# A change to a kernel

A Trainium2 kernel in Tile for eight cores. Each change is traced through the code before it is run; then its result is given, and at the end why.

## The inputs

From the reference program:

~~~python
D_MODEL = 1024
BATCH = 1
SEQ = 256
DEPTH = 1
HEAD_DIM = 64
MOBA_HEADS = D_MODEL // 128
MOBA_WIDTH = MOBA_HEADS * HEAD_DIM
DIFF_HEADS = D_MODEL // 256
DIFF_QK_WIDTH = DIFF_HEADS * 2 * HEAD_DIM
DIFF_VDIM = 2 * HEAD_DIM
DIFF_WIDTH = DIFF_HEADS * DIFF_VDIM
MIX_WIDTH = MOBA_WIDTH + DIFF_WIDTH
IN_WIDTH = 4 * MOBA_WIDTH + 2 * DIFF_QK_WIDTH + 2 * DIFF_WIDTH
MOBA_BLOCK = 256
MOBA_TOPK = 3
MOBA_QCHUNK = 32
DIFF_QBLOCK = 128
NORM_EPS = 1e-6
NEG_INF = -1e30
kernel_name = "hymba_moba_diffattn_alibi_block"
_drawn_inputs = setup_float32
def setup_float32(seed: int = 0) -> dict:
    key = jax.random.key(0)
    ks = jax.random.split(key, 13)
    f32 = jnp.float32
    nrm = lambda k, shape: jax.random.normal(k, shape, dtype=f32)
    return {
        "x": nrm(ks[0], (BATCH, SEQ, D_MODEL)),
        "norm_g": 1.0 + 0.02 * nrm(ks[1], (DEPTH, D_MODEL)),
        "w_in": nrm(ks[2], (DEPTH, D_MODEL, IN_WIDTH)) * D_MODEL ** -0.5,
        "moba_q_norm": 1.0 + 0.02 * nrm(ks[3], (DEPTH, HEAD_DIM)),
        "moba_k_norm": 1.0 + 0.02 * nrm(ks[4], (DEPTH, HEAD_DIM)),
        "diff_q_norm": 1.0 + 0.02 * nrm(ks[5], (DEPTH, HEAD_DIM)),
        "diff_k_norm": 1.0 + 0.02 * nrm(ks[6], (DEPTH, HEAD_DIM)),
        "lambda_q1": 0.1 * nrm(ks[7], (DEPTH, HEAD_DIM)),
        "lambda_k1": 0.1 * nrm(ks[8], (DEPTH, HEAD_DIM)),
        "lambda_q2": 0.1 * nrm(ks[9], (DEPTH, HEAD_DIM)),
        "lambda_k2": 0.1 * nrm(ks[10], (DEPTH, HEAD_DIM)),
        "diff_subln": 1.0 + 0.02 * nrm(ks[11], (DEPTH, DIFF_VDIM)),
        "w_out": nrm(ks[12], (DEPTH, MIX_WIDTH, D_MODEL)) * MIX_WIDTH ** -0.5,
    }
def setup_float32(seed=0):
    import zlib
    import numpy as np
    out = dict(_drawn_inputs(seed))
    spreads = {}
    factors = {'norm_g': 4.009,
     'moba_q_norm': 8.0,
     'moba_k_norm': 8.0,
     'diff_q_norm': 8.0,
     'diff_k_norm': 8.0,
     'lambda_q1': 25.992,
     'lambda_k1': 40.624,
     'lambda_q2': 21.78,
     'lambda_k2': 32.977,
     'diff_subln': 24.467}
    for name, (base, spread) in spreads.items():
        noise = np.random.default_rng([zlib.crc32(name.encode()), seed]).standard_normal(out[name].shape)
        drawn = base * np.exp(spread * noise) if base else spread * noise
        out[name] = __import__('jax').numpy.asarray(drawn.astype(out[name].dtype))
    for name, factor in factors.items():
        out[name] = (out[name] * factor).astype(out[name].dtype)
    return out
def setup_inputs():
    return {k: jnp.asarray(v).astype(jnp.bfloat16) for k, v in setup_float32(0).items()}
~~~

## The kernel

This version passes the check below.

~~~python
import numpy as np
import concourse.bass as bass
from concourse import mybir
BF = mybir.dt.bfloat16
F16 = mybir.dt.float16
F32 = mybir.dt.float32
F32R = mybir.dt.float32r
ALU = mybir.AluOpType
ACT = mybir.ActivationFunctionType
AX = mybir.AxisListType
ET = mybir.EngineType
GROUPS = [list(range(8))]
EPS = 1e-6
LAMBDA_INIT = 0.2
NEG = -1e30
WS = 16.0
def input_shard_spec():
    return {
        "w_in": (None, None, "core_a"),
        "w_out": (None, None, ("core_a", "core_b", "hbm")),
    }
def _core_table():
    rows = np.zeros((8, 128, 8), np.float32)
    for i in range(8):
        f, j = divmod(i, 4)
        if f == 0:
            s0, s1 = 2.0 ** -(2 * j + 1), 2.0 ** -(2 * j + 2)
        else:
            s0 = s1 = 2.0 ** (-2.0 * (j + 1))
        rows[i, :, 0] = f
        rows[i, :, 1] = 1 - f
        rows[i, :, 2] = s0
        rows[i, :, 3] = s1
        rows[i, :, 4] = f / 128.0
        rows[i, :, 5] = f * EPS + (1 - f)
    return rows
def kernel(tc, ins, outs):
    nc = tc.nc
    table = nc.inline_tensor(_core_table(), name="core_table")
    with (
        tc.sbuf_pool(name="sb", bufs=1) as sb,
        tc.psum_pool(name="ps", bufs=1) as ps,
        tc.manual_schedule(engines={ET.PE, ET.Activation, ET.DVE, ET.SP, ET.Pool}),
    ):
        _body(tc, nc, ins, outs, table, sb, ps)
def _body(tc, nc, ins, outs, table, sb, ps):
    x, w_in, w_out, out = ins["x"], ins["w_in"], ins["w_out"], outs[0]
    V, S, P, T = nc.vector, nc.scalar, nc.gpsimd, nc.tensor
    S.preload_act_table_set("natural_log_exp_and_others")
    x_sb = sb.tile([128, 2, 1024], BF, name="x_sb")
    for t in range(2):
        nc.sync.dma_start(out=x_sb[:, t, :], in_=x[0, t * 128:(t + 1) * 128, :])
    g8 = sb.tile([128, 8], BF, name="g8")
    nc.sync.dma_start(out=g8[:], in_=ins["norm_g"][0].rearrange("(p c) -> p c", c=8))
    lamv = sb.tile([128, 4, 64], BF, name="lamv")
    pid_a = S.partition_id()
    j_a = S.snap(pid_a % 4)
    pid_s = nc.sync.partition_id()
    j_s = nc.sync.snap(pid_s % 4)
    wv = w_in[0].rearrange("(p c) (s j e) -> p c s j e", c=8, s=4, j=4)
    wqk = sb.tile([128, 2, 8, 128], BF, name="wqk")
    wvg = sb.tile([128, 2, 8, 128], BF, name="wvg")
    def load_w(eng, j, s, dst, a=0, b=8):
        eng.dma_start(out=dst[:, a:b, :], in_=wv[:, a:b, s, bass.ds(j, 1), :].rearrange("p c o e -> p c (o e)"))
    for a in (0, 4):
        load_w(S, j_a, 1, wqk[:, 1, :, :], a, a + 4)
    for a in (0, 4):
        load_w(nc.sync, j_s, 0, wqk[:, 0, :, :], a, a + 4)
    ct = sb.tile([128, 8], F32, name="ct")
    nc.sync.dma_start(out=ct[:], in_=table[bass.ds(pid_s, 1), :, :].rearrange("o p k -> (o p) k"))
    for r, nm_ in enumerate(("lambda_q1", "lambda_k1", "lambda_q2", "lambda_k2")):
        nc.sync.dma_start(out=lamv[:, r, :], in_=ins[nm_][:, :].to_broadcast([128, 64]))
    load_w(nc.sync, j_s, 2, wvg[:, 0, :, :])
    load_w(nc.sync, j_s, 3, wvg[:, 1, :, :])
    wo = sb.tile([128, 8, 128], BF, name="wo")
    nc.sync.dma_start(out=wo[:], in_=w_out[0].rearrange("(r p) e -> p r e", p=128))
    zero = sb.tile([128, 128], BF, name="zero")
    V.memset(zero[:], 0.0)
    zwide = sb.tile([128, 512], BF, name="zwide")
    P.memset(zwide[:], 0.0)
    blk = sb.tile([128, 128], BF, name="blk")
    V.memset(blk[:], 0.0)
    V.memset(blk[0:64, 0:64], 1.0)
    V.memset(blk[64:128, 64:128], 1.0)
    one1 = sb.tile([128, 128], BF, name="one1")
    V.memset(one1[:], 1.0)
    ones = sb.tile([128, 128], BF, name="ones")
    V.memset(ones[:], 1.0)
    pid_v = V.partition_id()
    ident = sb.tile([128, 128], F16, name="ident")
    P.memset(ident[:], 1.0)
    P.affine_select(out=ident[:], in_=ident[:], pattern=[[-1, 128]], compare_op=ALU.is_equal, fill=0.0, base=0, channel_multiplier=1)
    identb = sb.tile([128, 128], BF, name="identb")
    V.tensor_copy(identb[:], ident[:])
    rows = sb.tile([5, 128], BF, name="rows")
    for r, nm_ in enumerate(("moba_q_norm", "moba_k_norm", "diff_q_norm", "diff_k_norm")):
        P.dma_start(out=rows[r:r + 1, :].rearrange("o (h d) -> o h d", h=2), in_=ins[nm_][:, :].unsqueeze(1).to_broadcast([1, 2, 64]))
    P.dma_start(out=rows[4:5, :], in_=ins["diff_subln"][:, :])
    dist = sb.tile([128, 256], F32, name="dist")
    P.iota(dist[:], pattern=[[1, 256]], base=-128, channel_multiplier=-1, allow_small_or_imprecise_dtypes=True)
    P.affine_select(out=dist[:, 128:256], in_=dist[:, 128:256], pattern=[[-1, 128]], compare_op=ALU.is_ge, fill=NEG, base=0, channel_multiplier=1)
    bias = sb.tile([128, 2, 256], BF, name="bias")
    lj = sb.tile([128, 2, 64], F32, name="lj")
    ld = sb.tile([128, 2], F32, name="ld")
    le = sb.tile([128, 2], F32, name="le")
    nl1 = sb.tile([128, 1], F32, name="nl1")
    lv = lamv[:].rearrange("p (h o) d -> p h o d", o=2)
    warm_ps = ps.tile([128, 128], F32, name="warm_ps", tag="E")
    def warm(n):
        for _ in range(n):
            T.matmul(warm_ps[:], zero[:], zero[:], start=True, stop=True)
    warm(34)
    sp = sb.tile([128, 2, 2], F32, name="sp")
    ms = sb.tile([128, 2], F32, name="ms")
    me = sb.tile([128, 2], F32, name="me")
    junk = sb.tile([128, 2, 1024], BF, name="junk")
    rstd = sb.tile([128, 2], F32, name="rstd")
    epsd = sb.tile([128, 2, 128], BF, name="epsd")
    xT = sb.tile([128, 8, 256], BF, name="xT")
    xg = sb.tile([128, 8, 256], BF, name="xg")
    xa_ps = [ps.tile([128, 4, 128], BF, name=f"xa_ps{t}", tag=f"A{t}") for t in range(2)]
    xb_ps = [ps.tile([128, 4, 128], BF, name=f"xb_ps{t}", tag=f"B{t}") for t in range(2)]
    g8f = sb.tile([128, 8], F32, name="g8f")
    g8w = sb.tile([128, 8], F32, name="g8w")
    wqkg = sb.tile([128, 2, 8, 128], F16, name="wqkg")
    TS = (slice(0, 128), slice(128, 256))
    CUT = 512
    def sumsq_act(t):
        S.activation(junk[:, t, 0:CUT], x_sb[:, t, 0:CUT], ACT.Square, accum_out=sp[:, t, 0:1])
    def sumsq_dve(t):
        V.scalar_tensor_tensor(out=junk[:, t, CUT:1024], in0=x_sb[:, t, CUT:1024], scalar=1.0, in1=x_sb[:, t, CUT:1024],
                               op0=ALU.mult, op1=ALU.mult, accum_out=sp[:, t, 1:2])
    def x_transpose(t):
        xv = x_sb[:, t, :].rearrange("p (d c) -> p c d", c=8)
        for c in range(8):
            T.transpose((xa_ps if c < 4 else xb_ps)[t][:, c % 4, :], xv[:, c, :], identb[:])
    def w_act(s, c):
        S.activation(wqkg[:, s, c, :], wqk[:, s, c, :], ACT.Copy, scale=g8w[:, c:c + 1])
    def w_dve(s, c):
        V.tensor_scalar(out=wqkg[:, s, c, :], in0=wqk[:, s, c, :], scalar1=g8w[:, c:c + 1], scalar2=None, op0=ALU.mult)
    def w_pool(s, c):
        P.tensor_scalar(out=wqkg[:, s, c, :], in0=wqk[:, s, c, :], scalar1=g8w[:, c:c + 1], scalar2=1.0, op0=ALU.mult, op1=ALU.mult)
    def xg_act(c):
        S.activation(xg[:, c, :], xT[:, c, :], ACT.Copy, scale=g8f[:, c:c + 1])
    def xg_dve(c):
        V.tensor_scalar(out=xg[:, c, :], in0=xT[:, c, :], scalar1=g8f[:, c:c + 1], scalar2=None, op0=ALU.mult)
    def xg_pool(c):
        P.tensor_scalar(out=xg[:, c, :], in0=xT[:, c, :], scalar1=g8f[:, c:c + 1], scalar2=1.0, op0=ALU.mult, op1=ALU.mult)
    x_transpose(0)
    x_transpose(1)
    sumsq_act(0)
    sumsq_dve(0)
    S.copy(xT[:, 0:4, TS[0]], xa_ps[0][:])
    V.tensor_copy(xT[:, 4:8, TS[0]], xb_ps[0][:])
    V.tensor_scalar(out=g8w[:], in0=g8[:], scalar1=WS, scalar2=None, op0=ALU.mult)
    S.copy(xT[:, 0:4, TS[1]], xa_ps[1][:])
    sumsq_dve(1)
    V.tensor_copy(xT[:, 4:8, TS[1]], xb_ps[1][:])
    sumsq_act(1)
    w_pool(1, 0)
    w_pool(1, 1)
    w_dve(1, 2)
    w_dve(1, 3)
    w_pool(1, 4)
    w_act(1, 7)
    w_dve(1, 5)
    w_dve(1, 6)
    V.tensor_tensor(out=ms[:], in0=sp[:, :, 0], in1=sp[:, :, 1], op=ALU.add)
    V.tensor_scalar(out=ms[:], in0=ms[:], scalar1=1.0 / 1024.0, scalar2=EPS, op0=ALU.mult, op1=ALU.add)
    V.tensor_scalar(out=me[:], in0=ms[:], scalar1=64.0 * EPS * WS * WS, scalar2=None, op0=ALU.mult)
    for t in range(2):
        V.tensor_scalar(out=epsd[:, t, :], in0=identb[:], scalar1=me[:, t:t + 1], scalar2=None, op0=ALU.mult)
    V.tensor_copy(g8f[:], g8[:])
    w_pool(0, 0)
    w_act(0, 1)
    w_dve(0, 2)
    w_dve(0, 3)
    small_ps = ps.tile([128, 5], F32, name="small_ps", tag="W")
    k_ps = ps.tile([128, 256], F32, name="k_ps", tag="C")
    q_ps = [ps.tile([128, 128], F32, name=f"q_ps{t}", tag=f"B{t}") for t in range(2)]
    ss_ps = ps.tile([128, 384], F32, name="ss_ps", tag="A0")
    ssq1_ps = ps.tile([128, 128], F32, name="ssq1_ps", tag="D")
    ssk, ssq = ss_ps[:, 0:256], (ss_ps[:, 256:384], ssq1_ps[:])
    KORDER = (0, 1, 2, 3, 4, 7, 5, 6)
    QORDER = (0, 1, 2, 3, 4, 5, 6, 7)
    def proj_q(t, a, b):
        for c in QORDER[a:b]:
            T.matmul(q_ps[t][:], wqkg[:, 0, c, :], xT[:, c, TS[t]], start=(c == QORDER[0]), stop=(c == QORDER[-1]))
    def add_eps(dst, src):
        T.matmul(dst, one1[:], src, start=True, stop=False)
    s_ps = [[None, None], [None, None]]
    p_sb = [sb.tile([128, 2, 128 * (t + 1)], F16, name=f"p_sb{t}") for t in range(2)]
    v_ps = ps.tile([128, 2, 128], F32, name="v_ps", tag="E")
    def score_bias(t, c):
        s_ps[t][c] = ps.tile([128, 128 * (t + 1)], F32, name=f"s_ps{t}{c}", tag=("A1", "D", "W", "A0")[2 * t + c])
        T.matmul(s_ps[t][c][:], ident[:], bias[:, c, 128 - t * 128:256], start=True, stop=False)
    def score(t, c):
        kn = 128 * (t + 1)
        T.matmul(s_ps[t][c][:], qT[c * 64:(c + 1) * 64, TS[t]], kT[c * 64:(c + 1) * 64, 0:kn], start=False, stop=True)
    XORDER = (0, 1, 5, 7, 2, 3, 4, 6)
    def proj_v(t):
        for c in XORDER:
            T.matmul(v_ps[:, t, :], xg[:, c, TS[t]], wvg[:, 0, c, :], start=(c == XORDER[0]), stop=(c == XORDER[-1]))
    cols = sb.tile([128, 5], F32, name="cols")
    gains = sb.tile([128, 4], F32, name="gains")
    gqk = sb.tile([128, 1], F32, name="gqk")
    hgain = sb.tile([128, 1], F32, name="hgain")
    sq = sb.tile([128, 2, 256], BF, name="sq")
    rs = sb.tile([128, 2, 256], F32, name="rs")
    kT = sb.tile([128, 256], F16, name="kT")
    qT = sb.tile([128, 256], F16, name="qT")
    nlam = sb.tile([128, 1], F32, name="nlam")
    inv = sb.tile([128, 1], F32, name="inv")
    al = sb.tile([128, 2], F32, name="al")
    oeps = sb.tile([128, 1], F32, name="oeps")
    identa = sb.tile([128, 2, 128], F16, name="identa")
    for c in KORDER:
        T.matmul(k_ps[:], wqkg[:, 1, c, :], xT[:, c, :], start=(c == KORDER[0]), stop=(c == KORDER[-1]))
    S.activation(sq[:, 1, :], k_ps[:], ACT.Square)
    add_eps(ssk, epsd[:])
    proj_q(0, 0, 4)
    proj_q(1, 0, 4)
    T.matmul(ssk, blk[:], sq[:, 1, :], start=False, stop=True)
    T.matmul(small_ps[:, 0:5], rows[:, :], ident[0:5, 0:5], start=True, stop=True)
    w_pool(0, 4)
    w_act(0, 5)
    w_dve(0, 6)
    w_dve(0, 7)
    proj_q(0, 4, 8)
    add_eps(ssq1_ps[:], epsd[:, 1, :])
    proj_q(1, 4, 8)
    add_eps(ssq[0], epsd[:, 0, :])
    S.activation(rs[:, 1, :], ssk, ACT.Ln, scale=1.0 / 64.0)
    S.activation(sq[:, 0, TS[0]], q_ps[0][:], ACT.Square)
    S.activation(sq[:, 0, TS[1]], q_ps[1][:], ACT.Square)
    S.activation(rs[:, 1, :], rs[:, 1, :], ACT.Exp, scale=-0.5)
    for t in range(2):
        T.matmul(ssq[t], blk[:], sq[:, 0, TS[t]], start=False, stop=True)
        S.activation(rs[:, 0, TS[t]], ssq[t], ACT.Ln)
    for t in range(2):
        S.activation(rs[:, 0, TS[t]], rs[:, 0, TS[t]], ACT.Exp, scale=-0.5)
    for c in range(2):
        P.tensor_scalar(out=bias[:, c, :], in0=dist[:], scalar1=ct[:, 2 + c:3 + c], scalar2=1.0, op0=ALU.mult, op1=ALU.mult)
    V.tensor_copy(cols[:], small_ps[:, 0:5])
    V.tensor_tensor(out=gains[:, 0:1], in0=cols[:, 0:1], in1=cols[:, 1:2], op=ALU.mult)
    V.tensor_tensor(out=gains[:, 1:2], in0=cols[:, 2:3], in1=cols[:, 3:4], op=ALU.mult)
    V.tensor_tensor(out=gains[:, 0:1], in0=gains[:, 0:1], in1=ct[:, 1:2], op=ALU.mult)
    V.scalar_tensor_tensor(out=gqk[:], in0=gains[:, 1:2], scalar=ct[:, 0:1], in1=gains[:, 0:1], op0=ALU.mult, op1=ALU.add)
    V.tensor_tensor(out=lj[:], in0=lv[:, :, 0, :], in1=lv[:, :, 1, :], op=ALU.mult)
    V.reduce_sum(ld[:], lj[:], axis=AX.X)
    xg_dve(0)
    xg_dve(1)
    for c in (2, 3, 4, 6):
        xg_pool(c)
    for t, c in ((0, 0), (1, 0), (0, 1), (1, 1)):
        score_bias(t, c)
    V.scalar_tensor_tensor(out=kT[:], in0=k_ps[:], scalar=gqk[:, 0:1], in1=rs[:, 1, :], op0=ALU.mult, op1=ALU.mult)
    for t in range(2):
        V.tensor_tensor(out=qT[:, TS[t]], in0=q_ps[t][:], in1=rs[:, 0, TS[t]], op=ALU.mult)
    for t, c in ((0, 0), (0, 1), (1, 0), (1, 1)):
        score(t, c)
    S.activation(le[:], ld[:], ACT.Exp)
    S.activation(rstd[:], ms[:], ACT.Ln)
    S.activation(rstd[:], rstd[:], ACT.Exp, scale=-0.5)
    xg_dve(5)
    xg_dve(7)
    def component_weights():
        V.tensor_scalar(out=nl1[:], in0=le[:, 1:2], scalar1=le[:, 0:1], scalar2=-LAMBDA_INIT, op0=ALU.subtract, op1=ALU.add)
        V.tensor_tensor(out=nlam[:], in0=nl1[:], in1=ct[:, 0:1], op=ALU.mult)
        V.tensor_scalar(out=inv[:], in0=nlam[:], scalar1=-1.0, scalar2=1.0, op0=ALU.mult, op1=ALU.max)
        V.tensor_tensor(out=inv[:], in0=inv[:], in1=nlam[:], op=ALU.max)
        V.reciprocal(al[:, 0:1], inv[:])
        V.scalar_tensor_tensor(out=al[:, 1:2], in0=nlam[:], scalar=al[:, 0:1], in1=ct[:, 1:2], op0=ALU.mult, op1=ALU.add)
        for c in range(2):
            P.tensor_scalar(out=identa[:, c, :], in0=ident[:], scalar1=al[:, c:c + 1], scalar2=1.0, op0=ALU.mult, op1=ALU.mult)
        P.tensor_tensor(out=oeps[:], in0=al[:, 0:1], in1=al[:, 0:1], op=ALU.mult)
        P.tensor_tensor(out=oeps[:], in0=oeps[:], in1=ct[:, 5:6], op=ALU.mult)
    def late_gains():
        V.tensor_scalar(out=gains[:, 2:3], in0=cols[:, 4:5], scalar1=ct[:, 0:1], scalar2=(1.0 - LAMBDA_INIT), op0=ALU.mult, op1=ALU.mult)
        V.tensor_tensor(out=hgain[:], in0=gains[:, 2:3], in1=ct[:, 1:2], op=ALU.add)
        V.tensor_scalar(out=ones[:], in0=ones[:], scalar1=ct[:, 4:5], scalar2=None, op0=ALU.mult)
    rd = sb.tile([128, 2, 128], F32, name="rd")
    onef = sb.tile([128, 128], F32, name="onef")
    rb_ps = ps.tile([128, 256], F32, name="rb_ps", tag="B0")
    rb = sb.tile([128, 256], F32, name="rb")
    P.memset(onef[:], 1.0)
    vs = sb.tile([128, 2, 2, 128], BF, name="vs")
    def v_copies():
        for t in range(2):
            for h in range(2):
                hs = slice(64 * h, 64 * h + 64)
                S.activation(vs[:, h, t, hs], v_ps[:, t, hs], ACT.Copy, scale=rstd[:, t:t + 1])
            for h in range(2):
                hs = slice(64 * h, 64 * h + 64)
                P.tensor_scalar(out=vs[:, 1 - h, t, hs], in0=vs[:, h, t, hs], scalar1=ct[:, 0:1], scalar2=1.0, op0=ALU.mult, op1=ALU.mult)
    nm = sb.tile([128, 2, 2], F32, name="nm")
    rsum = sb.tile([128, 2, 2], F32, name="rsum")
    dg = sb.tile([128, 2, 2, 128], F16, name="dg")
    def row_max(t, c):
        V.tensor_reduce(out=nm[:, t, c:c + 1], in_=s_ps[t][c][:], axis=AX.X, op=ALU.max, negate=True)
    def exp(t, c):
        S.activation(p_sb[t][:, c, :], s_ps[t][c][:], ACT.Exp, bias=nm[:, t, c:c + 1], accum_out=rsum[:, t, c:c + 1])
    def recip(t, c):
        V.reciprocal(rsum[:, t, c:c + 1], rsum[:, t, c:c + 1])
    def diagonal(t, c):
        V.tensor_scalar(out=dg[:, t, c, :], in0=identa[:, c, :], scalar1=rsum[:, t, c:c + 1], scalar2=None, op0=ALU.mult)
    pT0_ps = ps.tile([128, 2, 128], F32, name="pT0_ps", tag="B0")
    pT1_ps = [ps.tile([128, 2, 128], F32, name=f"pT1_ps{c}", tag=("B1", "A1")[c]) for c in range(2)]
    pT = [sb.tile([128, 2, t + 1, 128], F16, name=f"pT{t}") for t in range(2)]
    def p_transpose(t, c):
        for kb in range(t + 1):
            dst = pT0_ps[:, c, :] if t == 0 else pT1_ps[c][:, kb, :]
            T.matmul(dst, p_sb[t][:, c, kb * 128:(kb + 1) * 128], dg[:, t, c, :], start=True, stop=True)
    g_ps = ps.tile([128, 256], F32, name="g_ps", tag="C")
    warm_ps = ps.tile([128, 512], F32, name="warm1_ps", tag="B1")
    gn = sb.tile([128, 256], F32, name="gn")
    gm = sb.tile([128, 256], F32, name="gm")
    gs = sb.tile([128, 256], F32, name="gs")
    row_max(0, 0)
    exp(0, 0)
    row_max(0, 1)
    exp(0, 1)
    for t in range(2):
        V.tensor_scalar(out=rd[:, t, :], in0=identb[:], scalar1=rstd[:, t:t + 1], scalar2=None, op0=ALU.mult)
    T.matmul(rb_ps[:], onef[:], rd[:], start=True, stop=True)
    proj_v(0)
    proj_v(1)
    row_max(1, 0)
    exp(1, 0)
    row_max(1, 1)
    exp(1, 1)
    component_weights()
    V.tensor_copy(rb[:], rb_ps[:])
    late_gains()
    xr = sb.tile([128, 2, 128], BF, name="xr")
    V.tensor_copy(xr[:], x_sb[:, :, bass.ds(pid_v * 128, 128)])
    v_copies()
    for c in range(8):
        T.matmul(g_ps[:], wvg[:, 1, c, :], xg[:, c, :], start=(c == 0), stop=(c == 7))
    V.reciprocal(rsum[:, 0, :], rsum[:, 0, :])
    diagonal(0, 0)
    for _ in range(2):
        T.matmul(warm_ps[:], zero[:], zwide[:], start=True, stop=True)
    p_transpose(0, 0)
    V.tensor_tensor(out=gn[:], in0=g_ps[:], in1=rb[:], op=ALU.mult)
    P.tensor_scalar(out=gm[:], in0=gn[:], scalar1=-40.0, scalar2=1.0, op0=ALU.max, op1=ALU.mult)
    diagonal(0, 1)
    p_transpose(0, 1)
    recip(1, 0)
    recip(1, 1)
    diagonal(1, 0)
    p_transpose(1, 0)
    S.activation(gm[:], gm[:], ACT.Exp, scale=-1.0)
    S.copy(pT[0][:, :, 0, :], pT0_ps[:])
    S.activation(gm[:], gm[:], ACT.Ln, bias=1.0)
    diagonal(1, 1)
    p_transpose(1, 1)
    V.tensor_copy(pT[1][:, 0, :, :], pT1_ps[0][:])
    V.tensor_copy(pT[1][:, 1, :, :], pT1_ps[1][:])
    HALVES = (slice(0, 64), slice(64, 128))
    PIECES = [(t, r) for t in range(2) for r in HALVES]
    every = [sb.tile([128, 8, 64], BF, name=f"every{i}") for i in range(4)]
    yall = [sb.tile([128, 8, 128], BF, name=f"yall{t}") for t in range(2)]
    got = {}
    osq = sb.tile([128, 2, 128], BF, name="osq")
    og = sb.tile([128, 2, 128], F32, name="og")
    ors = sb.tile([128, 2, 128], F32, name="ors")
    mixT = [sb.tile([128, 64], BF, name=f"mixT{i}") for i in range(4)]
    y = [sb.tile([128, 128], BF, name=f"y{i}") for i in range(4)]
    oa_ps = [ps.tile([128, 128], F32, name=f"oa_ps{t}", tag=("D", "B0")[t]) for t in range(2)]
    ov_ps = [ps.tile([128, 128], F32, name=f"ov_ps{t}", tag=("W", "E")[t]) for t in range(2)]
    os_ps = [ps.tile([128, 128], F32, name=f"os_ps{t}", tag=("A0", "D")[t]) for t in range(2)]
    y_ps = [ps.tile([128, 128], F32, name=f"y_ps{i}", tag=("B1", "A1", "W", "B0")[i]) for i in range(4)]
    warm_ps = ps.tile([128, 512], F32, name="warm2_ps", tag="C")
    def values(t):
        n = 2 * (t + 1)
        for dst in (oa_ps[t], ov_ps[t]):
            for i in range(n):
                c, kb = i // (t + 1), i % (t + 1)
                T.matmul(dst[:], vs[:, c, kb, :], pT[t][:, c, kb, :], start=(i == 0), stop=(i == n - 1))
        S.activation(osq[:, t, :], oa_ps[t][:], ACT.Square)
    def sub_ln(t):
        S.activation(ors[:, t, :], os_ps[t][:], ACT.Ln, bias=oeps[:, 0:1])
    def sub_exp(t):
        S.activation(ors[:, t, :], ors[:, t, :], ACT.Exp, scale=-0.5)
    def gated(t):
        V.tensor_tensor(out=og[:, t, :], in0=ov_ps[t][:], in1=gs[:, TS[t]], op=ALU.mult)
    def mix(t):
        for i in (2 * t, 2 * t + 1):
            r = PIECES[i][1]
            V.tensor_tensor(out=mixT[i][:], in0=og[:, t, r], in1=ors[:, t, r], op=ALU.mult)
            got[i] = cc.remote_dma_broadcast_einops(every[i][:], mixT[i][:], remote_sem=cc.sems[i], repeat="R p f -> S p R f")
    with tc.collective(replica_groups=GROUPS, shared_outs=[b[:] for b in every + yall], sems=8) as cc:
        values(0)
        S.activation(gm[:], gm[:], ACT.Exp, scale=-1.0)
        T.matmul(os_ps[0][:], ones[:], osq[:, 0, :], start=True, stop=True)
        sub_ln(0)
        V.scalar_tensor_tensor(out=gs[:], in0=gn[:], scalar=hgain[:, 0:1], in1=gm[:], op0=ALU.mult, op1=ALU.mult)
        values(1)
        sub_exp(0)
        T.matmul(os_ps[1][:], ones[:], osq[:, 1, :], start=True, stop=True)
        gated(0)
        gated(1)
        mix(0)
        sub_ln(1)
        sub_exp(1)
        mix(1)
        for i, (t, r) in enumerate(PIECES):
            T.matmul(y_ps[i][r, :], ident[:, r], xr[:, t, :], start=True, stop=False)
        for _ in range(4):
            T.matmul(warm_ps[:], zero[:], zwide[:], start=True, stop=True)
        for i, (t, r) in enumerate(PIECES):
            cc.wait_inc(cc.sems[i], got[i], acquire=[every[i][:]])
            for k in range(8):
                T.matmul(y_ps[i][r, :], every[i][:, k, :], wo[:, k, :], start=False, stop=(k == 7))
            S.copy(y[i][r, :], y_ps[i][r, :])
            got[4 + i] = cc.remote_dma_broadcast_einops(yall[t][r], y[i][r, :], remote_sem=cc.sems[4 + i], repeat="R p f -> S p R f")
        for i, (t, r) in enumerate(PIECES):
            cc.wait_inc(cc.sems[4 + i], got[4 + i], acquire=[yall[t][r]])
    for t in range(2):
        for r in (slice(0, 48), slice(48, 128)):
            nc.sync.dma_start(out=out[0, t * 128 + r.start:t * 128 + r.stop, :], in_=yall[t][r].rearrange("p r e -> p (r e)"))
~~~

## The check

Each version is built for the chip and then run in the instruction-level simulator with its race detector on. The run must end, and the outputs must be finite and agree with the reference within bounds. A version can fail by a data race, a semaphore race, a deadlock, NaN or inf, wrong values, a read of memory that it has not written, or a refusal by the build. The simulator fills memory that was never written with NaN and refuses most reads of bytes that still belong to an earlier tile. Tile gives a tile its slot at its first write; tiles of one tag take their slots in the order in which the code first writes them, while other ready work may be reordered; a deadlock over slots is found when the kernel is built.

## Change 1, to the kernel above

~~~diff
--- before.py
+++ after.py
@@ -87,6 +87,8 @@
     ones = sb.tile([128, 128], BF, name="ones")
     V.memset(ones[:], 1.0)
     pid_v = V.partition_id()
+    onef = sb.tile([128, 128], F32, name="onef")
+    V.memset(onef[:], 1.0)
     ident = sb.tile([128, 128], F16, name="ident")
     P.memset(ident[:], 1.0)
     P.affine_select(out=ident[:], in_=ident[:], pattern=[[-1, 128]], compare_op=ALU.is_equal, fill=0.0, base=0, channel_multiplier=1)
@@ -109,10 +111,9 @@
     def warm(n):
         for _ in range(n):
             T.matmul(warm_ps[:], zero[:], zero[:], start=True, stop=True)
-    warm(34)
+    warm(22)
     sp = sb.tile([128, 2, 2], F32, name="sp")
     ms = sb.tile([128, 2], F32, name="ms")
-    me = sb.tile([128, 2], F32, name="me")
     junk = sb.tile([128, 2, 1024], BF, name="junk")
     rstd = sb.tile([128, 2], F32, name="rstd")
     epsd = sb.tile([128, 2, 128], BF, name="epsd")
@@ -126,9 +127,9 @@
     TS = (slice(0, 128), slice(128, 256))
     CUT = 512
     def sumsq_act(t):
-        S.activation(junk[:, t, 0:CUT], x_sb[:, t, 0:CUT], ACT.Square, accum_out=sp[:, t, 0:1])
+        S.activation(junk[:, t, 0:CUT], x_sb[:, t, 0:CUT], ACT.Square, scale=1.0 / 32.0, accum_out=sp[:, t, 0:1])
     def sumsq_dve(t):
-        V.scalar_tensor_tensor(out=junk[:, t, CUT:1024], in0=x_sb[:, t, CUT:1024], scalar=1.0, in1=x_sb[:, t, CUT:1024],
+        V.scalar_tensor_tensor(out=junk[:, t, CUT:1024], in0=x_sb[:, t, CUT:1024], scalar=1.0 / 1024.0, in1=x_sb[:, t, CUT:1024],
                                op0=ALU.mult, op1=ALU.mult, accum_out=sp[:, t, 1:2])
     def x_transpose(t):
         xv = x_sb[:, t, :].rearrange("p (d c) -> p c d", c=8)
@@ -150,13 +151,14 @@
     x_transpose(1)
     sumsq_act(0)
     sumsq_dve(0)
+    V.tensor_scalar(out=g8w[:], in0=g8[:], scalar1=WS, scalar2=None, op0=ALU.mult)
     S.copy(xT[:, 0:4, TS[0]], xa_ps[0][:])
     V.tensor_copy(xT[:, 4:8, TS[0]], xb_ps[0][:])
-    V.tensor_scalar(out=g8w[:], in0=g8[:], scalar1=WS, scalar2=None, op0=ALU.mult)
+    V.tensor_copy(g8f[:], g8[:])
+    sumsq_act(1)
+    sumsq_dve(1)
     S.copy(xT[:, 0:4, TS[1]], xa_ps[1][:])
-    sumsq_dve(1)
     V.tensor_copy(xT[:, 4:8, TS[1]], xb_ps[1][:])
-    sumsq_act(1)
     w_pool(1, 0)
     w_pool(1, 1)
     w_dve(1, 2)
@@ -164,23 +166,21 @@
     w_pool(1, 4)
     w_act(1, 7)
     w_dve(1, 5)
+    V.scalar_tensor_tensor(out=ms[:], in0=sp[:, :, 0], scalar=EPS, in1=sp[:, :, 1], op0=ALU.add, op1=ALU.add)
     w_dve(1, 6)
-    V.tensor_tensor(out=ms[:], in0=sp[:, :, 0], in1=sp[:, :, 1], op=ALU.add)
-    V.tensor_scalar(out=ms[:], in0=ms[:], scalar1=1.0 / 1024.0, scalar2=EPS, op0=ALU.mult, op1=ALU.add)
-    V.tensor_scalar(out=me[:], in0=ms[:], scalar1=64.0 * EPS * WS * WS, scalar2=None, op0=ALU.mult)
-    for t in range(2):
-        V.tensor_scalar(out=epsd[:, t, :], in0=identb[:], scalar1=me[:, t:t + 1], scalar2=None, op0=ALU.mult)
-    V.tensor_copy(g8f[:], g8[:])
+    for t in range(2):
+        V.tensor_scalar(out=epsd[:, t, :], in0=identb[:], scalar1=ms[:, t:t + 1], scalar2=64.0 * EPS * WS * WS, op0=ALU.mult, op1=ALU.mult)
+    xg_pool(2)
     w_pool(0, 0)
     w_act(0, 1)
     w_dve(0, 2)
     w_dve(0, 3)
-    small_ps = ps.tile([128, 5], F32, name="small_ps", tag="W")
+    small_ps = ps.tile([128, 5], F32, name="small_ps", tag="A1")
     k_ps = ps.tile([128, 256], F32, name="k_ps", tag="C")
     q_ps = [ps.tile([128, 128], F32, name=f"q_ps{t}", tag=f"B{t}") for t in range(2)]
-    ss_ps = ps.tile([128, 384], F32, name="ss_ps", tag="A0")
-    ssq1_ps = ps.tile([128, 128], F32, name="ssq1_ps", tag="D")
-    ssk, ssq = ss_ps[:, 0:256], (ss_ps[:, 256:384], ssq1_ps[:])
+    ssk_ps = ps.tile([128, 256], F32, name="ssk_ps", tag="A0")
+    ssq_ps = [ps.tile([128, 128], F32, name=f"ssq_ps{t}", tag="WD"[t]) for t in range(2)]
+    ssk, ssq = ssk_ps[:], (ssq_ps[0][:], ssq_ps[1][:])
     KORDER = (0, 1, 2, 3, 4, 7, 5, 6)
     QORDER = (0, 1, 2, 3, 4, 5, 6, 7)
     def proj_q(t, a, b):
@@ -218,6 +218,8 @@
         T.matmul(k_ps[:], wqkg[:, 1, c, :], xT[:, c, :], start=(c == KORDER[0]), stop=(c == KORDER[-1]))
     S.activation(sq[:, 1, :], k_ps[:], ACT.Square)
     add_eps(ssk, epsd[:])
+    for t in range(2):
+        add_eps(ssq[t], epsd[:, t, :])
     proj_q(0, 0, 4)
     proj_q(1, 0, 4)
     T.matmul(ssk, blk[:], sq[:, 1, :], start=False, stop=True)
@@ -227,13 +229,12 @@
     w_dve(0, 6)
     w_dve(0, 7)
     proj_q(0, 4, 8)
-    add_eps(ssq1_ps[:], epsd[:, 1, :])
     proj_q(1, 4, 8)
-    add_eps(ssq[0], epsd[:, 0, :])
     S.activation(rs[:, 1, :], ssk, ACT.Ln, scale=1.0 / 64.0)
     S.activation(sq[:, 0, TS[0]], q_ps[0][:], ACT.Square)
     S.activation(sq[:, 0, TS[1]], q_ps[1][:], ACT.Square)
     S.activation(rs[:, 1, :], rs[:, 1, :], ACT.Exp, scale=-0.5)
+    S.activation(le[:], ld[:], ACT.Exp)
     for t in range(2):
         T.matmul(ssq[t], blk[:], sq[:, 0, TS[t]], start=False, stop=True)
         S.activation(rs[:, 0, TS[t]], ssq[t], ACT.Ln)
@@ -242,48 +243,28 @@
     for c in range(2):
         P.tensor_scalar(out=bias[:, c, :], in0=dist[:], scalar1=ct[:, 2 + c:3 + c], scalar2=1.0, op0=ALU.mult, op1=ALU.mult)
     V.tensor_copy(cols[:], small_ps[:, 0:5])
+    V.tensor_tensor(out=lj[:], in0=lv[:, :, 0, :], in1=lv[:, :, 1, :], op=ALU.mult)
     V.tensor_tensor(out=gains[:, 0:1], in0=cols[:, 0:1], in1=cols[:, 1:2], op=ALU.mult)
     V.tensor_tensor(out=gains[:, 1:2], in0=cols[:, 2:3], in1=cols[:, 3:4], op=ALU.mult)
+    V.reduce_sum(ld[:], lj[:], axis=AX.X)
     V.tensor_tensor(out=gains[:, 0:1], in0=gains[:, 0:1], in1=ct[:, 1:2], op=ALU.mult)
+    xg_dve(0)
     V.scalar_tensor_tensor(out=gqk[:], in0=gains[:, 1:2], scalar=ct[:, 0:1], in1=gains[:, 0:1], op0=ALU.mult, op1=ALU.add)
-    V.tensor_tensor(out=lj[:], in0=lv[:, :, 0, :], in1=lv[:, :, 1, :], op=ALU.mult)
-    V.reduce_sum(ld[:], lj[:], axis=AX.X)
-    xg_dve(0)
     xg_dve(1)
-    for c in (2, 3, 4, 6):
+    for c in (3, 4, 6):
         xg_pool(c)
-    for t, c in ((0, 0), (1, 0), (0, 1), (1, 1)):
+    for t, c in ((0, 0), (1, 1), (1, 0), (0, 1)):
         score_bias(t, c)
     V.scalar_tensor_tensor(out=kT[:], in0=k_ps[:], scalar=gqk[:, 0:1], in1=rs[:, 1, :], op0=ALU.mult, op1=ALU.mult)
     for t in range(2):
         V.tensor_tensor(out=qT[:, TS[t]], in0=q_ps[t][:], in1=rs[:, 0, TS[t]], op=ALU.mult)
     for t, c in ((0, 0), (0, 1), (1, 0), (1, 1)):
         score(t, c)
-    S.activation(le[:], ld[:], ACT.Exp)
     S.activation(rstd[:], ms[:], ACT.Ln)
     S.activation(rstd[:], rstd[:], ACT.Exp, scale=-0.5)
-    xg_dve(5)
-    xg_dve(7)
-    def component_weights():
-        V.tensor_scalar(out=nl1[:], in0=le[:, 1:2], scalar1=le[:, 0:1], scalar2=-LAMBDA_INIT, op0=ALU.subtract, op1=ALU.add)
-        V.tensor_tensor(out=nlam[:], in0=nl1[:], in1=ct[:, 0:1], op=ALU.mult)
-        V.tensor_scalar(out=inv[:], in0=nlam[:], scalar1=-1.0, scalar2=1.0, op0=ALU.mult, op1=ALU.max)
-        V.tensor_tensor(out=inv[:], in0=inv[:], in1=nlam[:], op=ALU.max)
-        V.reciprocal(al[:, 0:1], inv[:])
-        V.scalar_tensor_tensor(out=al[:, 1:2], in0=nlam[:], scalar=al[:, 0:1], in1=ct[:, 1:2], op0=ALU.mult, op1=ALU.add)
-        for c in range(2):
-            P.tensor_scalar(out=identa[:, c, :], in0=ident[:], scalar1=al[:, c:c + 1], scalar2=1.0, op0=ALU.mult, op1=ALU.mult)
-        P.tensor_tensor(out=oeps[:], in0=al[:, 0:1], in1=al[:, 0:1], op=ALU.mult)
-        P.tensor_tensor(out=oeps[:], in0=oeps[:], in1=ct[:, 5:6], op=ALU.mult)
-    def late_gains():
-        V.tensor_scalar(out=gains[:, 2:3], in0=cols[:, 4:5], scalar1=ct[:, 0:1], scalar2=(1.0 - LAMBDA_INIT), op0=ALU.mult, op1=ALU.mult)
-        V.tensor_tensor(out=hgain[:], in0=gains[:, 2:3], in1=ct[:, 1:2], op=ALU.add)
-        V.tensor_scalar(out=ones[:], in0=ones[:], scalar1=ct[:, 4:5], scalar2=None, op0=ALU.mult)
     rd = sb.tile([128, 2, 128], F32, name="rd")
-    onef = sb.tile([128, 128], F32, name="onef")
     rb_ps = ps.tile([128, 256], F32, name="rb_ps", tag="B0")
     rb = sb.tile([128, 256], F32, name="rb")
-    P.memset(onef[:], 1.0)
     vs = sb.tile([128, 2, 2, 128], BF, name="vs")
     def v_copies():
         for t in range(2):
@@ -316,22 +297,35 @@
     gn = sb.tile([128, 256], F32, name="gn")
     gm = sb.tile([128, 256], F32, name="gm")
     gs = sb.tile([128, 256], F32, name="gs")
+    V.tensor_scalar(out=nl1[:], in0=le[:, 1:2], scalar1=le[:, 0:1], scalar2=-LAMBDA_INIT, op0=ALU.subtract, op1=ALU.add)
     row_max(0, 0)
     exp(0, 0)
+    V.tensor_tensor(out=nlam[:], in0=nl1[:], in1=ct[:, 0:1], op=ALU.mult)
     row_max(0, 1)
     exp(0, 1)
+    V.tensor_scalar(out=inv[:], in0=nlam[:], scalar1=-1.0, scalar2=1.0, op0=ALU.mult, op1=ALU.max)
+    xg_dve(5)
+    V.tensor_tensor(out=inv[:], in0=inv[:], in1=nlam[:], op=ALU.max)
+    row_max(1, 0)
+    exp(1, 0)
+    V.reciprocal(al[:, 0:1], inv[:])
+    xg_dve(7)
+    V.scalar_tensor_tensor(out=al[:, 1:2], in0=nlam[:], scalar=al[:, 0:1], in1=ct[:, 1:2], op0=ALU.mult, op1=ALU.add)
+    row_max(1, 1)
+    exp(1, 1)
+    for c in range(2):
+        P.tensor_scalar(out=identa[:, c, :], in0=ident[:], scalar1=al[:, c:c + 1], scalar2=1.0, op0=ALU.mult, op1=ALU.mult)
+    P.tensor_tensor(out=oeps[:], in0=al[:, 0:1], in1=al[:, 0:1], op=ALU.mult)
+    P.tensor_tensor(out=oeps[:], in0=oeps[:], in1=ct[:, 5:6], op=ALU.mult)
     for t in range(2):
         V.tensor_scalar(out=rd[:, t, :], in0=identb[:], scalar1=rstd[:, t:t + 1], scalar2=None, op0=ALU.mult)
     T.matmul(rb_ps[:], onef[:], rd[:], start=True, stop=True)
     proj_v(0)
     proj_v(1)
-    row_max(1, 0)
-    exp(1, 0)
-    row_max(1, 1)
-    exp(1, 1)
-    component_weights()
+    V.tensor_scalar(out=gains[:, 2:3], in0=cols[:, 4:5], scalar1=ct[:, 0:1], scalar2=(1.0 - LAMBDA_INIT), op0=ALU.mult, op1=ALU.mult)
     V.tensor_copy(rb[:], rb_ps[:])
-    late_gains()
+    V.tensor_tensor(out=hgain[:], in0=gains[:, 2:3], in1=ct[:, 1:2], op=ALU.add)
+    V.tensor_scalar(out=ones[:], in0=ones[:], scalar1=ct[:, 4:5], scalar2=None, op0=ALU.mult)
     xr = sb.tile([128, 2, 128], BF, name="xr")
     V.tensor_copy(xr[:], x_sb[:, :, bass.ds(pid_v * 128, 128)])
     v_copies()
~~~

### Trace

1. The hunks in order.
 - `onef` moves up: F32 [128,128], memset now on Vector rather than GpSimd.
 - `warm(34)` becomes `warm(22)`; tile `me` goes.
 - `sumsq_act` gains scale 1/32; `sumsq_dve` gets scalar 1/1024.
 - `g8w`, `g8f`, `sumsq_act(1)` and `sumsq_dve(1)` move earlier.
 - `ms` becomes one `scalar_tensor_tensor`; `epsd` reads `ms` with two scalars; `xg_pool(2)` comes early.
 - PSUM tags: `small_ps` W to A1; `ss_ps` and `ssq1_ps` become `ssk_ps` (A0) and `ssq_ps0/1` (W, D).
 - `add_eps` for both q halves is issued before `proj_q`.
 - `S.activation(le[:], ld[:], ACT.Exp)` moves up to just after the k-side `rs` Exp.
 - `lj`, `reduce_sum` into `ld`, `xg_dve(0)` are interleaved with the gains; channel 2 leaves the pool loop; the `score_bias` order changes.
 - `component_weights` and `late_gains` are dissolved, the first interleaved with `row_max`/`exp`; `xg_dve(5)`, `xg_dve(7)` move down.

2. `onef`. Does the matmul still read ones? `V.memset(onef[:], 1.0)` precedes `T.matmul(rb_ps[:], onef[:], rd[:], ...)`; the old tile line and the `P.memset` are removed, so one name and one writer remain. Closed. The warm matmuls write only `warm_ps` in tag E, which nothing reads; a smaller count changes no value.

3. Mean-square arithmetic. Activation computes func(scale*in+bias), so Square with 1/32 sums x²/1024 over columns 0:512. The Vector half forms (x·1/1024)·x over 512:1024. `ms` = (sp0 + EPS) + sp1, the same as (sp0+sp1)/1024 + EPS in the old form. Operands are `sp[:, :, 0]` and `sp[:, :, 1]`, both [128,2], written by both t = 0 and t = 1 calls before `ms`. `epsd` = identb · ms · 64·EPS·WS², which is what `me` supplied. An AP first scalar and an immediate second is the form used in `nl1`. Closed with equal values.

4. `me` was removed: does any reader remain? Its only reader was the old `epsd` line, which now has `ms[:, t:t + 1]`. Closed.

5. `xg_pool(2)`. It reads `xT[:, 2, :]` and `g8f`. `g8f` is written by `V.tensor_copy(g8f[:], g8[:])` further up, and xT 0:4 by the two `S.copy` lines, all earlier in the program. GpSimd touches SBUF only. The later loop is now `(3, 4, 6)` and channels 0, 1, 5, 7 go through `xg_dve`, so each of 0..7 is written once. XORDER reads all eight after `xg_dve(7)`. Closed.

6. PSUM tags, by first write.
 - A0: `xa_ps0`, `ssk_ps`, `s_ps11`, `os_ps0`.
 - A1: `xa_ps1`, `small_ps`, `s_ps00`, `pT1_ps1`, a `y_ps`.
 - W: `ssq_ps0`, `s_ps10`, `ov_ps0`, a `y_ps`.
 - D: `ssq_ps1`, `s_ps01`, `oa_ps0`, `os_ps1`.
 Does PE block on a slot whose release needs PE work behind it? `s_ps00` waits for `cols`, which needs only the small matmul already issued. `s_ps11` waits for the Ln of `ssk`. `s_ps10` and `s_ps01` wait for the Ln reads of `ssq`, whose second matmuls stand earlier on PE. No such cycle arises from the tags.

7. Accumulation groups in `ssq_ps`. Each half now has its own bank. `add_eps` starts with `start=True`, and `T.matmul(ssq[t], blk[:], ..., start=False, stop=True)` adds to it; `proj_q` between them writes B0 and B1. The Trainium skill's PSUM page says a first matmul clears the bits of its whole bank by quadrant, and no other group shares W or D here. `ssk` likewise has A0 to itself. Closed, and cleaner than the earlier shared `ss_ps`.

8. The moved Exp. The line is now
 `S.activation(rs[:, 1, :], rs[:, 1, :], ACT.Exp, scale=-0.5)`
 `S.activation(le[:], ld[:], ACT.Exp)`
 followed by the `for t in range(2)` loop over `ssq`. Who writes `ld` before this? `ld = sb.tile([128, 2], F32, name="ld")` only declares it. No memset or DMA names `ld`. The sole writer is `V.reduce_sum(ld[:], lj[:], axis=AX.X)`.

9. Where does that writer stand in the new text? The order is: the `le` Exp; the `ssq` loop; the `rs` Exp loop; the two `bias` ops; `V.tensor_copy(cols[:], ...)`; `lj`; the two gains; then `V.reduce_sum(ld...)`. The diff removes the old `lj`/`ld` pair after `gains[:, 0:1]` and adds the new pair after the `cols` copy, still below the Exp. In the old text the Exp stood after `score`, below the reduce. So the move lifts the reader past its only writer.

10. Could the dependency tracking repair it? The edges come from the access history of the tile as instructions are traced. When the Exp is traced, `ld` has no write, so no read-after-write edge exists. The later reduce sees an earlier reader and can only be ordered after it. The engines are under `manual_schedule`, and on each engine the order that the text gives stands. So the Exp reads `ld` before its one write on every schedule: these bytes have no earlier write under that name, and the tile has not even taken its slot, which it gets at first write.

11. Is the bad value consumed? `nl1` reads both columns of `le`, then `nlam`, `inv`, `al`, `identa`, `oeps`. Even core types with ct[:,0] = 0 multiply it in, so a NaN there would spread, though the read itself is met first. No second Exp of `ld` remains, since the old line is removed after `score`.

12. Remaining places, briefly. The dissolved blocks keep their order: `nl1`, `nlam`, `inv`, `inv` max, `al0`, `al1`, then `identa` and `oeps` on GpSimd; `gains[:, 2:3]` precedes `hgain`. `rd` reads `rstd`, written on Scalar before `exp(0, 0)`. `rb_ps` in B0 follows `q_ps0`, last read by the `qT` product, and `pT0_ps` follows the `rb` copy. `row_max(1, *)` on Vector needs scores already issued on PE, and `rb_ps` waits on nothing behind it. No fault in these.

13. Weighing. The read of `ld` by the moved Exp, ahead of its only writer, is certain on every schedule. Should the simulator let the bytes through, they would be the NaN fill and show up as NaN, which is the second candidate; a refusal over the unallocated tile would still be that same unwritten read. The forecast is that the version fails, first as a read of memory that was never written.

Verdict before the run: it reads memory that it has not written, or goes out of bounds (chance of passing: 3 in 100).

### Result

The version read memory that it had not written, or went out of bounds.

~~~text
concourse.bass_interp.WorkerFailure: Worker process crashed during simulation: 1 (exit code 1), 2 (exit code 1), 3 (exit code 1), 4 (exit code 1), 5 (exit code 1), 6 (exit code 1), 7 (exit code 1), 8 (exit code 1)
Worker 1 raised RuntimeError: Attempt to read data for sbuf tensor ld_163 (id: 25) accessed memory that's uninitialized
(The other workers' errors are in this exception's `raised`, and on stderr.)
~~~

## Trying a fix

Steps 8 to 10 found this fault: "sbuf tensor ld_163" in Worker 1's message is the `ld` that the moved `le` Exp reads before its only writer. The repair lifts `lj` and `reduce_sum` above it, which keeps the early Exp; lowering the Exp would not.

~~~diff
--- before.py
+++ after.py
@@ -235,4 +235,6 @@
     S.activation(sq[:, 0, TS[1]], q_ps[1][:], ACT.Square)
     S.activation(rs[:, 1, :], rs[:, 1, :], ACT.Exp, scale=-0.5)
+    V.tensor_tensor(out=lj[:], in0=lv[:, :, 0, :], in1=lv[:, :, 1, :], op=ALU.mult)
+    V.reduce_sum(ld[:], lj[:], axis=AX.X)
     S.activation(le[:], ld[:], ACT.Exp)
     for t in range(2):
@@ -244,8 +246,6 @@
         P.tensor_scalar(out=bias[:, c, :], in0=dist[:], scalar1=ct[:, 2 + c:3 + c], scalar2=1.0, op0=ALU.mult, op1=ALU.mult)
     V.tensor_copy(cols[:], small_ps[:, 0:5])
-    V.tensor_tensor(out=lj[:], in0=lv[:, :, 0, :], in1=lv[:, :, 1, :], op=ALU.mult)
     V.tensor_tensor(out=gains[:, 0:1], in0=cols[:, 0:1], in1=cols[:, 1:2], op=ALU.mult)
     V.tensor_tensor(out=gains[:, 1:2], in0=cols[:, 2:3], in1=cols[:, 3:4], op=ALU.mult)
-    V.reduce_sum(ld[:], lj[:], axis=AX.X)
     V.tensor_tensor(out=gains[:, 0:1], in0=gains[:, 0:1], in1=ct[:, 1:2], op=ALU.mult)
     xg_dve(0)
~~~

With the pair above the Exp, both columns of `ld` are written first and the read gets its edge. The pair needs only `lamv` and the Vector work before it, none of which waits on a later Scalar line, so no cycle arises. Other moved readers, `xg_pool(2)`, `epsd` and `nl1`, stand below their writers. A second fault behind the first, in the changed PSUM tags or the regrouped sums, is possible but looks unlikely. Chance of passing: 92 in 100.

The patched version passed the check.

The run confirms that with `lj` and `reduce_sum` above the Exp the unwritten read is gone and the check found no second fault behind it; the patched version was not run on a chip. The patch cures the fault. It gives up the change's interleaving of that pair with the gains, since both now stand before the `cols` copy on Vector. Moving only the Exp below `reduce_sum` would also order them, but change Scalar's order.

## Why change 1 failed

The deciding rule is that a read gets its read-after-write dependency only from writes that stand earlier in the text; it comes from Tile's access tracking.

A chip would be harmed too: by the code, `le` would be the exponential of leftover SBUF bytes and would feed `nl1`, `nlam`, `inv`, `al` and `identa` (not run).

The trace in hindsight. Steps 8 to 10 decided it, and they hold. The unwritten read came as forecast.

Step 10's "the order that the text gives stands" rests on what `manual_schedule` does, which the printed lines do not show; the finding does not need it, since an Exp traced before the reduce gets no edge on it either way, and the later reduce, which writes what the Exp reads, is ordered after it. The result settles step 13's open alternative: the simulator refused the read itself rather than letting a NaN travel on. The patched version passes with the changes of steps 3, 5, 6 and 7 in it, which supports those steps, though no run tested one of them alone.

To carry over. When a change moves one instruction up past others in Tile code, find the last write of each of its inputs and check that it still stands above the new place, since a reader traced before a write gets no wait for that write: it reads older bytes, or bytes never written where that write was the only one.
